# Two-layer modulated transformer with SSM, sliding-window and latent attention branches

A Trainium2 kernel in Tile, and a series of changes to it. Each change is traced through the code, then its result is given.

The kernel unrolls two layers in Python; in each one, activations pass a modulated norm, three token-mixing branches with gates, an output projection and a feed-forward block. Most products run as `mm3`, three TensorE matmuls over F32R high and low parts that `wsplit`, `hilo` and `norm` produce on ScalarE and VectorE. Modulation vectors for the first norm of layer 0 come from `mod_pe`, which multiplies by the weights on TensorE, transposes the two rows into a PSUM tile `tp`, copies `tp` into `mod[0]`, and finishes `mod[0]` and `gm` in `mod_end`. Activations live in one tag `u` of 74 SBUF slots, most weights in rings `raw`, `hi` and `lo`, and PSUM tiles in tags `"mm"`, `"s"` and `"t"` with 4, 2 and 2 slots. Tracked reads and writes order the engines, and a slot changes hands once the last reader of its tile is done.

## The inputs

The reference program's inputs, by name, type and shape:

~~~text
x: float32 [1, 256, 1024]
c: float32 [1, 1024]
ctx: float32 [1, 256, 1024]
c_ctx: float32 [1024]
w_mod: float32 [2, 1024, 6144]
b_mod: float32 [2, 6144]
norm1_g: float32 [2, 1024]
norm2_g: float32 [2, 1024]
w_in: float32 [2, 1024, 7904]
ssm_conv_w: float32 [2, 5, 1536]
ssm_conv_b: float32 [2, 1536]
ssm_dt_bias: float32 [2, 2, 16]
ssm_a_log: float32 [2, 2, 16]
ssm_d: float32 [2, 16]
ssm_norm_g: float32 [2, 1024]
swa_q_norm_g: float32 [2, 128]
swa_k_norm_g: float32 [2, 128]
swa_sink: float32 [2, 8]
mla_q_lat_g: float32 [2, 384]
mla_kv_lat_g: float32 [2, 256]
w_mla_uq: float32 [2, 384, 1536]
w_mla_ukv: float32 [2, 256, 2048]
mla_q_norm_g: float32 [2, 192]
mla_k_norm_g: float32 [2, 192]
w_p_ssm: float32 [2, 1024, 1024]
w_p_swa: float32 [2, 1024, 1024]
w_p_mla: float32 [2, 1024, 1024]
w_out: float32 [2, 1024, 1024]
w_ffn_in: float32 [2, 1024, 5632]
w_ffn_out: float32 [2, 2816, 1024]
~~~

## The kernel

This version passes the check below. Parts that the changes do not touch are left out, as marked.

~~~python
import math
from contextlib import ExitStack
from itertools import chain
import numpy as np
import concourse.bass as bass
import concourse.tile as tile
from concourse import mybir
F32 = mybir.dt.float32
F32R = mybir.dt.float32r
BF16 = mybir.dt.bfloat16
AF = mybir.ActivationFunctionType
ALU = mybir.AluOpType
AX = mybir.AxisListType
PSUM = bass.MemoryType.PSUM
DRAM = bass.MemoryType.DRAM
P = 128
D = 1024
KT = 8
SEQ = 256
CTX = 256
DEPTH = 2
EPS = 1e-6
HID = 2816
HT = HID // P
NH = 8
NSSM = 16
NEG = -1.0e30
SWA_SCALE = 128 ** -0.5
MLA_SCALE = 192 ** -0.5
WB = 1024
NU = 74
NRAW = 4
NHI = 3
AHEAD = 200
LAG = 1
R = (2, 4, 6)
F_MOD = (1.5, 0.1)
F_SSM = (6.0, 6.0)
F_SWA = (((5, 0), (4, 1.3)), ((5, 0), (4, 1.3)))
F_MLA = (((1.5, 2.6), (1.5, 2.6), (1.5, 2.6), (4.6, 0)), ((1.5, 2.6), (1.5, 2.6), (1.5, 2.6), (4.6, 0)))
def weave(main, *fills):
    acc = [0.0] * len(fills)
    for x in main:
        for i, fill in enumerate(fills):
            acc[i] += x[i] if isinstance(x, tuple) else x or 0
            while acc[i] > 0:
                c = next(fill, 1e9) or 0.3
                acc[i] -= abs(c)
                if c < 0:
                    break
def drain(gen):
    for _ in gen:
        pass
class Kern:
    def __init__(self, tc, nc, d, es):
        self.tc, self.nc, self.d, self.es = tc, nc, d, es
        self.n = 0
        self.c = es.enter_context(tc.tile_pool(name="const", bufs=1))
        self.lp = es.enter_context(tc.tile_pool(name="layer", bufs=1))
        self.sm = es.enter_context(tc.tile_pool(name="small", bufs=3))
        self.w = es.enter_context(tc.tile_pool(name="wts", bufs=2))
        self.u = es.enter_context(tc.tile_pool(name="units", bufs=NU))
        self.pp = es.enter_context(tc.tile_pool(name="psum", bufs=4, space=PSUM))
        self.dr = es.enter_context(tc.tile_pool(name="scr", bufs=1, space=DRAM))
    def nm(self, s):
        self.n += 1
        return f"{s}_{self.n}"
    def U(self, dt=F32, name="u"):
        return self.u.tile([P, 512], dt, tag="u", name=self.nm(name))
    def HL(self, name, n=512):
        if n == 512:
            return self.U(F32R, name + "h"), self.U(F32R, name + "l")
        t = self.U(F32R, name)
        return t[:, 0:256], t[:, 256:512]
    def S(self, shape, tag, dt=F32, bufs=None):
        return self.sm.tile(list(shape), dt, tag=tag, name=self.nm(tag), bufs=bufs)
    def PS(self, tag):
        return self.pp.tile([P, 512], F32, tag=tag, name=self.nm(tag), bufs={"mm": 4, "s": 2, "t": 2}[tag])
    def wraw(self, src, n):
        raw = self.w.tile([P, WB], F32, tag="raw", name=self.nm("raw"), bufs=NRAW)
        self.nc.sync.dma_start(raw[:, :n], src)
        return raw
    def wsplit(self, src, n):
        nc = self.nc
        raw = self.wraw(src, n)
        hi = self.w.tile([P, WB], F32R, tag="hi", name=self.nm("hi"), bufs=NHI)
        lo = self.w.tile([P, WB], F32R, tag="lo", name=self.nm("lo"), bufs=NHI)
        with self.tc.high_priority(AHEAD):
            nc.scalar.activation(hi[:, :n], raw[:, :n], AF.Copy)
            nc.vector.tensor_tensor(lo[:, :n], raw[:, :n], hi[:, :n].bitcast(F32), ALU.subtract)
        return hi, lo
    def mm3(self, out, a, b, start, stop):
        mm = self.nc.tensor.matmul
        mm(out, a[0], b[0], start=start, stop=False)
        mm(out, a[0], b[1], start=False, stop=False)
        mm(out, a[1], b[0], start=False, stop=stop)
    def hilo(self, hi, lo, src, scale=None):
        nc = self.nc
        if scale is None:
            nc.scalar.activation(hi, src, AF.Copy)
            nc.vector.tensor_tensor(lo, src, hi.bitcast(F32), ALU.subtract)
        else:
            nc.scalar.activation(hi, src, AF.Identity, scale=scale)
            nc.vector.scalar_tensor_tensor(lo, src, scale, hi.bitcast(F32), ALU.mult, ALU.subtract)
    def rsqrt(self, out, v):
        self.nc.gpsimd.tensor_tensor(out, v, self.mhalf[:, 0 : v.free_size()], ALU.pow)
    def setup(self):
        nc, d, c = self.nc, self.d, self.c
        def load(name, shape, pool=None, dt=F32, src=None):
            t = (pool or c).tile(list(shape), dt, name="c_" + name)
            nc.scalar.dma_start(t, d[name] if src is None else src)
            return t
        self.cT = load("cT", [P, KT, 2])
        self.crowd = [self.U(name="crow") for _ in range(2)]
        for j in range(2):
            nc.scalar.dma_start(self.crowd[j][0:2, :], d["crow"][:, j * 512 : j * 512 + 512])
        self.ident = load("ident", [P, P])
        self.ones = c.tile([P, P], F32, name="ones")
        nc.gpsimd.memset(self.ones, 1.0)
        self.mhalf = c.tile([P, 32], F32, name="mhalf")
        nc.gpsimd.memset(self.mhalf, -0.5)
        th = self.S([P, KT, 2], "cth")
        self.cs = c.tile([P, KT, 2], F32, name="cs")
        nc.scalar.activation(th, self.cT, AF.Tanh, scale=0.5)
        nc.vector.scalar_tensor_tensor(self.cs, th, 1.0, self.cT, ALU.add, ALU.mult)
        nc.vector.tensor_scalar(self.cs, self.cs, 0.5, None, ALU.mult)
        for t in self.crowd:
            th = self.U(name="cth")
            nc.scalar.activation(th[0:2, :], t[0:2, :], AF.Tanh, scale=0.5)
            nc.vector.scalar_tensor_tensor(t[0:2, :], th[0:2, :], 1.0, t[0:2, :], ALU.add, ALU.mult)
            nc.vector.tensor_scalar(t[0:2, :], t[0:2, :], 0.5, None, ALU.mult)
        self.mod = [c.tile([P, 48, 2], F32, name=f"mod{l}") for l in range(DEPTH)]
        self.gm = [[c.tile([P, KT, 2], F32, name=f"gm{l}{i}") for i in range(2)] for l in range(DEPTH)]
        x = self.load_x()
        self.bmod = load("b_mod", [P, DEPTH, 48])
        self.g1 = load("g1", [P, DEPTH, KT])
        self.g2 = load("g2", [P, DEPTH, KT])
        self.triu = load("triu", [P, P])
        self.tril = load("tril", [P, P])
        self.params(0)
        return x
    def masks(self):
        nc, c = self.nc, self.c
        self.identb = c.tile([P, P], BF16, name="identb")
        nc.vector.tensor_copy(self.identb, self.ident)
        self.maskb = c.tile([P, 2, P], BF16, name="maskb")
        nc.vector.tensor_scalar(self.maskb[:, 0, :], self.tril, -NEG, NEG, ALU.mult, ALU.add)
        nc.vector.tensor_scalar(self.maskb[:, 1, :], self.triu, -NEG, NEG, ALU.mult, ALU.add)
    def mod_pe(self, l, ch):
        nc = self.nc
        ps = [self.PS("mm")[0:2, :] for _ in range(2)]
        for k in range(KT):
            raw = self.wraw(self.d["w_mod"][l, ch, k], 1024)
            for j in range(2):
                nc.tensor.matmul(ps[j], self.cs[:, k, :], raw[:, j * 512 : j * 512 + 512], start=(k == 0), stop=(k == KT - 1))
            if k < KT - 1:
                yield
        tp = self.PS("t")
        for j in range(2):
            row = self.U(name="modr")[0:2, :]
            nc.scalar.activation(row, ps[j], AF.Copy)
            for m in range(4):
                o = 2 * (4 * j + m)
                nc.tensor.transpose(tp[:, o : o + 2], row[:, m * P : (m + 1) * P], self.ident[0:2, 0:2])
        o = self.mod[l][:, ch * 8 : ch * 8 + 8, :]
        nc.vector.tensor_copy(o, tp[:, 0:16].rearrange("p (m s) -> p m s", s=2))
        self.mod_end(l, ch)
        yield
    def mod_rows(self):
        nc = self.nc
        sel = self.c.tile([P, 2, P], F32, name="sel")
        self.crow = []
        for s in range(2):
            nc.vector.tensor_copy(sel[0:2, s, :], self.ident[0:2, s : s + 1].to_broadcast([2, P]))
            for j in range(2):
                ps = self.PS("s")
                nc.tensor.matmul(ps, sel[0:2, s, :], self.crowd[j][0:2, :], start=True, stop=True)
                t = self.U(name="crow")
                nc.scalar.activation(t, ps, AF.Copy)
                self.crow.append(t)
    def mod_dve(self, l, ch):
        nc = self.nc
        for m in range(8):
            raw = [self.U(name="mraw") for _ in range(2)]
            for j in range(2):
                nc.sync.dma_start(raw[j], self.d["w_modT"][l, ch, m][:, j * 512 : j * 512 + 512])
            for s in range(2):
                o = self.mod[l][:, ch * 8 + m, s : s + 1]
                for j in range(2):
                    junk = self.S([P, 512], "junk", dt=BF16, bufs=1)
                    nc.vector.tensor_tensor_reduce(junk, raw[j], self.crow[2 * s + j], 1.0,
                                                   o if j else 0.0, ALU.mult, ALU.add, o)
                if m == 7 and s == 1:
                    self.mod_end(l, ch)
                yield 1.0
    def mod_end(self, l, ch):
        nc = self.nc
        o = self.mod[l][:, ch * 8 : ch * 8 + 8, :]
        b = self.bmod[:, l, ch * 8 : ch * 8 + 8].unsqueeze(2).to_broadcast([P, 8, 2])
        nc.vector.tensor_tensor(o, o, b, ALU.add)
        if ch in (1, 4):
            g = (self.g1 if ch == 1 else self.g2)[:, l, :].unsqueeze(2).to_broadcast([P, KT, 2])
            gm = self.gm[l][0 if ch == 1 else 1]
            nc.vector.tensor_scalar(gm, o, 1.0, None, ALU.add)
            nc.vector.tensor_tensor(gm, gm, g, ALU.mult)
        elif ch in (2, 5):
            nc.vector.tensor_scalar(o, o, 0.5, None, ALU.mult)
    def norm(self, l, which, streams, x, accs, hs, rest=None):
        nc = self.nc
        gm = self.gm[l][which]
        sh = self.mod[l][:, which * 24 : which * 24 + 8, :]
        bcs, late = {}, []
        def stats(s):
            acc = accs[s]
            st = self.PS("t")
            for j in range(2):
                nc.tensor.matmul(st[:, j : j + 1], acc[:, j * P : (j + 1) * P], self.ones[:, 0:1], start=True, stop=True)
            v = self.S([P, 2], "nv")
            nc.vector.tensor_scalar(v, st[:, 0:2], 1.0 / D, EPS, ALU.mult, ALU.add)
            bcs[s] = self.S([P, 2], "nrs")
            self.rsqrt(bcs[s], v)
        def factor(s):
            dg = self.U(name="ndg")[:, 0:256]
            for j in range(2):
                nc.vector.tensor_scalar(dg[:, j * P : (j + 1) * P], self.ident, bcs[s][:, j : j + 1], None, ALU.mult)
            bcs[s] = self.PS("t")
            nc.tensor.matmul(bcs[s][:, 0:256], self.ones, dg, start=True, stop=True)
        def part(k, s):
            if k == len(hs):
                hs.append((self.U(F32R, "hh"), self.U(F32R, "hl")))
            c = slice(s * 256, s * 256 + 256)
            t = self.U(name="nt")[:, 0:256]
            nc.vector.scalar_tensor_tensor(t, x(k, s), gm[:, k, s : s + 1], bcs[s][:, 0:256], ALU.mult, ALU.mult)
            hi, lo = hs[k][0][:, c], hs[k][1][:, c]
            nc.scalar.activation(hi, t, AF.Identity, bias=sh[:, k, s : s + 1])
            late.append((lo, t, sh[:, k, s : s + 1], hi, (k, s)))
        if rest is None:
            for s in streams:
                stats(s)
            for s in streams:
                factor(s)
            todo = [(k, s) for k in range(KT) for s in streams]
        else:
            rest[0]()
            stats(0)
            rest[1]()
            factor(0)
            todo = [(k, s) for s in streams for k in range(KT)]
        for i, ks in enumerate(todo):
            part(*ks)
            if rest and i == R[0]:
                rest[2]()
            if rest and i == R[1]:
                stats(1)
            if rest and i == R[2]:
                factor(1)
            if len(late) > 1:
                yield self.norm_lo(*late.pop(0))
        yield self.norm_lo(*late.pop(0))
    def norm_lo(self, lo, t, sh, hi, ks):
        self.nc.vector.scalar_tensor_tensor(lo, t, sh, hi.bitcast(F32), ALU.add, ALU.subtract)
        return ks
    def sq_acc(self, accs, k, s, ap):
        nc = self.nc
        if k == 0:
            if s == 0:
                self.acc = self.U(name="acc")
            accs[s] = self.acc[:, s * 256 : s * 256 + 256]
            nc.scalar.activation(accs[s], ap, AF.Square)
        else:
            sq = self.U(name="nsq")[:, 0:256]
            nc.scalar.activation(sq, ap, AF.Square)
            nc.vector.tensor_tensor(accs[s], accs[s], sq, ALU.add)
    def lin_a(self, src, act, cols):
        ps = self.PS("mm")
        n = cols.stop - cols.start
        hi, lo = self.wsplit(src, 1024)
        for k in range(KT):
            w = slice(k * P, (k + 1) * P)
            self.mm3(ps[:, :n], (hi[:, w], lo[:, w]), (act[k][0][:, cols], act[k][1][:, cols]), k == 0, k == KT - 1)
        return ps[:, :n]
    def lin_as(self, srcs, act, cols):
        n = cols.stop - cols.start
        ws = [self.wsplit(src, 1024) for src in srcs]
        pss = [self.PS("mm")[:, :n] for _ in srcs]
        for k in range(KT):
            w = slice(k * P, (k + 1) * P)
            for ps, (hi, lo) in zip(pss, ws):
                self.mm3(ps, (hi[:, w], lo[:, w]), (act[k][0][:, cols], act[k][1][:, cols]), k == 0, k == KT - 1)
        return pss
    def lin_an(self, srcs, act, norm):
        ws = [self.wsplit(src, 1024) for src in srcs]
        pss = []
        for k, s in norm:
            if not pss:
                pss = [self.PS("mm") for _ in srcs]
            w, c = slice(k * P, (k + 1) * P), slice(s * 256, s * 256 + 256)
            for ps, (hi, lo) in zip(pss, ws):
                self.mm3(ps[:, c], (hi[:, w], lo[:, w]), (act[k][0][:, c], act[k][1][:, c]), k == 0, k == KT - 1)
        return pss
    def lin_b(self, blocks, act, n, tts, whole=False):
        pss = {tt: self.PS("mm") for tt in tts}
        k0, tot = 0, sum(b[1] for b in blocks)
        for src, nk in blocks:
            hi, lo = self.wsplit(src, nk * n)
            for tt in tts:
                for k in range(nk):
                    a = act[k0 + k]
                    c = slice(tt * P, (tt + 1) * P)
                    w = slice(k * n, (k + 1) * n)
                    self.mm3(pss[tt][:, :n], (a[0][:, c], a[1][:, c]), (hi[:, w], lo[:, w]),
                             k0 + k == 0, k0 + k == tot - 1)
            k0 += nk
            if not whole:
                yield len(tts) * nk * 3 * n / 2400
        return pss
    def lin_bn(self, blocks, act, n, norm):
        ws = [(*self.wsplit(src, nk * n), nk) for src, nk in blocks[:-1]]
        pss = []
        def mm(w, i, k, s):
            for tt in (2 * s, 2 * s + 1):
                c = slice(tt * P, (tt + 1) * P)
                w_ = slice(i * n, (i + 1) * n)
                self.mm3(pss[tt][:, :n], (act[k][0][:, c], act[k][1][:, c]), (w[0][:, w_], w[1][:, w_]), k == 0, k == KT - 1)
        k1 = KT - blocks[-1][1]
        for k, s in norm:
            if not pss:
                pss = [self.PS("mm") for _ in range(4)]
# ... lines 329 to 334 left out
            if k == 3 or k == 7:
                yield 0
        w = self.wsplit(blocks[-1][0], blocks[-1][1] * n)
        for s in (0, 1):
            for k in range(k1, KT):
                mm(w, k - k1, k, s)
        return pss
    def lin_t(self, ws, act, n, tt):
        ps = self.PS("mm")
        k0, tot = 0, sum(w[1] for w in ws)
        c = slice(tt * P, (tt + 1) * P)
        for (hi, lo), nk in ws:
            for k in range(nk):
                w = slice(k * n, (k + 1) * n)
                self.mm3(ps[:, :n], (act[k0][0][:, c], act[k0][1][:, c]), (hi[:, w], lo[:, w]), k0 == 0, k0 == tot - 1)
                k0 += 1
        return ps
    def params(self, l):
        nc, d, lp = self.nc, self.d, self.lp
        def load(name, shape):
            t = lp.tile(list(shape), F32, tag="p_" + name, name=self.nm("p_" + name))
            nc.scalar.dma_start(t, d[name][l])
            return t
# ... lines 358 to 363 left out
        a = lp.tile([P, 32], F32, tag="p_a", name=self.nm("a"))
# ... lines 365 to 367 left out
        ns = lp.tile([P, 8], F32, tag="p_ns", name=self.nm("ns"))
# ... lines 369 to 371 left out
    def tables(self, l):
# ... lines 373 to 380 left out
        for i in range(2):
            g = gr[:, 2 * P + i * 64 : 2 * P + (i + 1) * 64]
            gk = lp.tile([P, 64], F32, tag=f"p_gk{i}", name=self.nm("gk"))
            nc.vector.tensor_copy(gk, g)
            p["gkr"].append(gk)
            for key, src, w, g in (("rs", ropes, P, gr[:, i * P : (i + 1) * P]), ("rm", ropem, 64, g)):
                t = lp.tile([P, 2, 2, w], F32, tag=f"p_{key}{i}", name=self.nm(key))
                nc.vector.tensor_tensor(t[:, 0], src[:, 0], g.unsqueeze(1).to_broadcast([P, 2, w]), ALU.mult)
                v = lambda ap: ap.rearrange("p (a b f) -> p a b f", a=2, b=2)
                for b in range(2):
                    for tt in range(2):
                        nc.vector.tensor_tensor(v(t[:, 1, tt])[:, :, b], v(src[:, 1, tt])[:, :, b],
                                                v(g)[:, :, 1 - b], ALU.mult)
                p[key].append(t)
# ... lines 395 to 411 left out
        def blocks():
            for qts, sink, vt, scale, ys, split, fill in heads:
                hd = len(ys)
                ys.append(None)
                y = self.HL("y", n) if split else self.U(name="y")
                groups = {}
                for i, (score, kts, col) in enumerate(qts):
                    last = i == len(qts) - 1
                    end = last or qts[i + 1][2] // 2 != col // 2
                    fin = (lambda hd=hd, ys=ys, y=y: ys.__setitem__(hd, y)) if last else None
                    yield score, kts, col, sink, vt, y, groups, end, split, fin, scale, fill
# ... lines 423 to 476 left out
    def attend_pv(self, pts, kts, g, vt, y, split, fin):
        O = self.PS("mm")
        for i, k in enumerate(kts):
            c = slice((i % 2) * 256, (i % 2) * 256 + 256)
            self.mm3(O[:, 0:256], vt(k), (pts[i // 2][0][:, c], pts[i // 2][1][:, c]), i == 0, i == len(kts) - 1)
        c = slice(g * 256, g * 256 + 256)
        if split:
            self.hilo(y[0][:, c], y[1][:, c], O[:, 0:256])
        else:
            self.nc.scalar.activation(y[:, c], O[:, 0:256], AF.Copy)
        if fin:
            fin()
    def ssm_inproj(self, l, h, norm):
# ... lines 490 to 567 left out
        scr = self.scr = self.dr.tile([P, P], F32, tag="scr", name=self.nm("scr"))
# ... lines 569 to 576 left out
        def first(m):
            n = cols(m).stop
            ps = self.lin_a(self.d["w_xbc"][l, m], h, cols(m))
            x, v = xv[m] = self.U(name="cx"), self.U(name="cv")
            def out():
                nc.scalar.activation(x[:, :n], ps, AF.Copy)
                nc.scalar.activation(v[:, :n], ps, AF.Identity, scale=w[:, m, 2:3], bias=p["convb"][:, m : m + 1])
            return out
        def second(m):
            n = cols(m).stop
            x, v = xv[m]
            r3 = lambda t: t[:, :n].rearrange("p (s t) -> p s t", s=n // 256)
            for j in (0, 1, 3, 4):
                i, o = slice(max(0, j - 2), 256 + min(0, j - 2)), slice(max(0, 2 - j), 256 + min(0, 2 - j))
                nc.vector.scalar_tensor_tensor(r3(v)[:, :, o], r3(x)[:, :, i], w[:, m, j : j + 1], r3(v)[:, :, o], ALU.mult, ALU.add)
            t = th[m] = self.U(name="cth")
            nc.scalar.activation(t[:, :n], v[:, :n], AF.Tanh)
        def third(m):
            n = cols(m).stop
            t, v = th.pop(m), xv[m][1]
            nc.vector.scalar_tensor_tensor(v[:, :n], t[:, :n], 1.0, v[:, :n], ALU.add, ALU.mult)
            if m >= 10:
                self.cTt[m - 10] = v
            elif m >= 8:
                self.bT[m - 8] = v
# ... lines 602 to 633 left out
    def zproj(self, l, h, tts):
        nc = self.nc
        self.z = {}
        for g in range(2):
            pss = yield from self.lin_b([(self.d["w_z"][l, g, i], 2) for i in range(4)], h, 512, tts)
            for tt in tts:
                t = self.U(name="z")
                nc.scalar.activation(t, pss[tt], AF.Tanh, scale=0.5)
                nc.vector.scalar_tensor_tensor(t, t, 1.0, pss[tt], ALU.add, ALU.mult)
                self.z[tt, g] = t
# ... lines 644 to 654 left out
        def state_x(i):
            if i < len(chains):
                g, tt, dr, _, _ = chains[i]
                xd = xds[i] = self.U(name="xd")
                nc.gpsimd.tensor_tensor(v8(xd), v8(self.xs[tt, g]), b64(self.wd[:, tt, dr, hs(g)]), ALU.mult)
# ... lines 660 to 674 left out
        def loads(i):
            if i < len(steps):
                g, tt, q = steps[i]
                eb[i] = [self.U(name="ef"), self.U(name="eb")]
                for dr in range(2):
                    r0 = tt * 32 + dr * 16 + 8 * g + 4 * q
                    nc.sync.dma_start(e3(eb[i][dr]), self.scr[r0 : r0 + 4, :].partition_broadcast(P))
# ... lines 682 to 702 left out
        def second(i):
            g, tt, q = steps[i]
            e, cb = eb[i], tile_[g, tt]
            for j in range(4):
                hh = 8 * g + 4 * q + j
                sl = e[1][:, j * P : (j + 1) * P]
                nc.vector.scalar_tensor_tensor(sl, cb[:, 1], self.dt[:, tt, 1, hh : hh + 1], sl, ALU.mult, ALU.add)
            nc.vector.tensor_tensor(e[0], e[0], e[1], ALU.mult)
# ... lines 711 to 731 left out
        def fourth(i):
            g, tt, q = steps[i]
            if q == 1:
                for u in yos.pop((g, tt)):
                    nc.gpsimd.tensor_tensor(self.xs[tt, g], self.xs[tt, g], u, ALU.add)
        def fifth(i):
            g, tt, q = steps[i]
            if q == 1:
                z = self.z[tt, g]
                nc.vector.tensor_tensor(z, z, self.xs[tt, g], ALU.mult)
                sq = self.U(name="sq")
                nc.scalar.activation(sq, z, AF.Square, accum_out=ss[:, tt, g : g + 1])
# ... lines 744 to 871 left out
        def vt(k):
            o = slice((k % 2) * 256 + g * P, (k % 2) * 256 + g * P + P)
            return vh[k // 2][:, o], vl[k // 2][:, o]
        def score(i, tt):
            c = slice(tt * P, (tt + 1) * P)
            def f(ps, nk):
                k0 = 0 if tt < 2 else 256
                a = (qT[i][0][:, c], qT[i][1][:, c])
                self.mm3(ps[:, :nk], a, (kh[:, k0 : k0 + nk], kl[:, k0 : k0 + nk]), True, tt >= 2)
                if tt < 2:
                    o = slice((1 - tt) * P, (1 - tt) * P + P)
                    nc.tensor.matmul(ps[:, o], self.identb, self.maskb[:, tt, :], start=False, stop=True)
            return f
# ... lines 885 to 936 left out
    def mla_pair(self, l, hp, tts):
# ... lines 938 to 984 left out
        for j in range(2):
            ps = self.PS("t")
            for tt in range(4):
                nc.tensor.transpose(ps[:, tt * P : (tt + 1) * P],
                                    kr[tt // 2][:, (tt % 2) * 256 + j * P : (tt % 2) * 256 + j * P + P], self.ident)
            kh, kl = self.U(F32R, "kTh"), self.U(F32R, "kTl")
            self.hilo(kh, kl, ps, scale=p["gmla"][:, 1:2])
            kT.append((kh, kl))
            yield -0.9
# ... lines 994 to 1008 left out
        for j in range(2):
            ps = self.PS("t")
            for tt in tts:
                nc.tensor.transpose(ps[:, tt * P : (tt + 1) * P], qr[tt][:, j * P : (j + 1) * P], self.ident)
            a, b = self.HL("qT", n)
            self.hilo(a[:, :n], b[:, :n], ps[:, :n], scale=p["gmla"][:, 0:1])
            qT.append((a, b))
            yield 0.2 * nt
        for j in range(2):
            ps = self.PS("t")
            for tt in tts:
                nc.tensor.transpose(ps[:, tt * P : (tt + 1) * P], rot[tt][:, j].rearrange("p c w -> p (c w)"), self.ident)
            a = self.U(F32R, "qR")
            nc.scalar.activation(a[:, :n], ps[:, :n], AF.Copy)
# ... lines 1023 to 1026 left out
    def mla_heads(self, l, hp, tts):
# ... lines 1028 to 1030 left out
        def head(j):
            kh, kl = kT[j]
            def vt(k):
                o = slice((k % 2) * 256 + j * P, (k % 2) * 256 + j * P + P)
                return vh[k // 2][:, o], vl[k // 2][:, o]
            def score(tt):
                c = slice(tt * P, (tt + 1) * P)
                def f(ps, nk):
                    k0 = 0 if tt < 2 else 256
                    ks = slice(k0, k0 + nk)
                    self.mm3(ps[:, :nk], (qT[j][0][:, c], qT[j][1][:, c]), (kh[:, ks], kl[:, ks]), True, False)
                    nc.tensor.matmul(ps[:, :nk], qR[j][:, c], rh[:, ks], start=False, stop=False)
                    nc.tensor.matmul(ps[:, :nk], qR[j][0:64, c], rl[0:64, ks], start=False, stop=True)
                return f
            return [(score(tt), (0, 1, 2, 3) if tt < 2 else (2, 3), tt) for tt in tts], None, vt
        for j in range(2):
            yield head(j)
    def gates(self, l, b, h, cols, out):
        nc = self.nc
        n = cols.stop - cols.start
        for m in range(KT):
            ps = self.lin_a(self.d["w_g"][l, b * 8 + m], h, cols)
            if n == 512:
                t = self.U(name="gate")
                nc.scalar.activation(t, ps, AF.Tanh, scale=0.5)
                o = self.dr.tile([P, 512], F32, tag=f"gate{b}{m}", name=self.nm("gated"))
# ... lines 1057 to 1064 left out
            yield n / 100
    def fetch(self, src, name):
        if src.space != DRAM:
            return src
        t = self.U(name=name)
        self.nc.sync.dma_start(t, src)
        return t
    def branch(self, l, b, ys, gates, merged, cols):
        nc = self.nc
        n = cols.stop - cols.start
        ahead = self.lin_as([self.d["w_p"][l, b, m] for m in range(3)], ys, cols) if b == 2 else ()
        for m in range(KT):
            t = self.fetch(gates[m], "gt")
            mg = self.fetch(merged[m], "mg") if b else None
            ps = ahead[m] if m < len(ahead) else self.lin_a(self.d["w_p"][l, b, m], ys, cols)
            nc.vector.scalar_tensor_tensor(t, t, 1.0, ps, ALU.add, ALU.mult)
            if b:
                nc.gpsimd.tensor_tensor(t, t, mg, ALU.add)
            if b == 2:
                hi, lo = self.HL("mg", n)
                self.hilo(hi, lo, t)
                merged[m] = (hi, lo)
            elif n == 512:
                o = self.dr.tile([P, 512], F32, tag=f"merged{b}{m}", name=self.nm("mergedd"))
# ... lines 1089 to 1093 left out
    def split(self, ys, cols):
        out = []
        for y in ys:
            a, b = self.HL("ys", cols.stop)
            self.hilo(a[:, cols], b[:, cols], y[:, cols])
            out.append((a, b))
        return out
    def residual(self, l, ps, ch, m, src, dst, streams, accs):
        for s in streams:
            self.nc.vector.scalar_tensor_tensor(dst(m, s), ps[:, s * 256 : s * 256 + 256], self.mod[l][:, ch * 8 + m, s : s + 1],
                                                src(m, s), ALU.mult, ALU.add)
            if accs is not None:
                self.sq_acc(accs, m, s, dst(m, s))
    def load_x(self):
        xs = []
        for k in range(KT):
            t = self.U(name="x")
            self.nc.scalar.dma_start(t, self.d["xT"][:, k, :])
            xs.append(t)
        return lambda k, s=None: xs[k] if s is None else xs[k][:, s * 256 : s * 256 + 256]
    def layer(self, l, x, accs, rest):
        nc, d = self.nc, self.d
        last = l == DEPTH - 1
        cols = slice(0, 256) if last else slice(0, 512)
        n = cols.stop
        tts = range(2) if last else range(4)
        streams = (0,) if last else (0, 1)
        h = []
        norm = self.norm(l, 0, (0, 1), x, accs, h, rest)
        if rest is None:
            drain(norm)
            norm = None
        gt, merged = [[], [], []], [None] * KT
        gates = lambda b: self.gates(l, b, h, cols, gt[b])
        branch = lambda b, ys: self.branch(l, b, ys, gt[b], merged, cols)
        if l == 0:
            self.masks()
        post = chain(self.ssm_inproj(l, h, norm), self.tables(l))
        for _ in range(5):
            next(post)
        drain(self.ssm_conv(l, h, last, post))
        drain(post)
        fill = chain(self.zproj(l, h, tts), self.swa_kv(l, h), gates(0))
        weave(self.ssm_core(l, tts, F_SSM[l]), fill)
        drain(fill)
        q = [self.swa_q(l, h, g, tts) for g in range(2)]
        out = self.ssm_out(tts)
        for _ in zip(out, q[0]):
            pass
        drain(out)
        drain(q[0])
        for _ in range(5):
            next(q[1])
        ys = self.yssm
        self.pair, self.cqT = {}, None
        mod = iter(())
        if not last:
            self.mod_rows()
            mod = chain(*[self.mod_dve(0, ch) for ch in (2, 4, 3)])
        ysw, ym = [], []
        def branch1():
            while len(ysw) < NH or ysw[-1] is None:
                yield 0.3
            yield from branch(1, self.split(ysw, cols))
        def pairs():
            while self.cqT is None:
                yield -0.1
            for hp in range(4):
                yield from self.mla_pair(l, hp, tts)
        other = chain(branch(0, ys), q[1], self.mla_prep(l, h, tts), gates(1), gates(2), branch1())
        pairs = pairs()
        def heads():
            for g in range(2):
                while g not in self.qT:
                    next(other, None)
                for x in self.swa_heads(l, g, tts):
                    yield *x, SWA_SCALE, ysw, False, (*F_SWA[l][g], F_MOD[0])
            for hp in range(4):
                while self.cqT is None:
                    next(other, None)
                while hp not in self.pair:
                    next(pairs, None)
                for x in self.mla_heads(l, hp, tts):
                    yield *x, MLA_SCALE, ym, True, (*F_MLA[l][hp], F_MOD[1])
        weave(self.attend(heads(), n), other, pairs, mod)
        drain(other)
        drain(mod)
        drain(branch(2, ym))
        mg = merged
        if l == 0:
            x = self.load_x()
        accs = {}
        ahead = self.lin_as([d["w_o"][l, m] for m in range(3)], mg, cols)
        for m in range(KT if last else KT - 2):
            ps = ahead[m] if m < 3 else self.lin_a(d["w_o"][l, m], mg, cols)
            self.residual(l, ps, 2, m, x, x, streams, accs)
            if m == 4 and not last:
                self.mod_rows()
        rest = None
        if not last:
            ms = (KT - 2, KT - 1)
            ws = [self.wsplit(d["w_o"][l, m], 1024) for m in ms]
            pss = [self.PS("mm") for _ in ms]
            def mm(i, s):
                c = slice(s * 256, s * 256 + 256)
                for k in range(KT):
                    w = slice(k * P, (k + 1) * P)
                    self.mm3(pss[i][:, c], [v[:, w] for v in ws[i]], (mg[k][0][:, c], mg[k][1][:, c]), k == 0, k == KT - 1)
            xa, acca = x, accs
            res = lambda i, s: self.residual(l, pss[i], 2, ms[i], xa, xa, (s,), acca)
            for i in range(2):
# ... lines 1205 to 1208 left out
        if not last:
            mod = chain(self.mod_dve(0, 5), *[self.mod_dve(1, ch) for ch in range(6)])
        h = []
        norm = self.norm(l, 1, streams, x, accs, h, rest)
        acts = []
        if last:
            drain(norm)
            ahead = self.lin_as([d["w_fi"][l, j] for j in range(3)], h, cols)
        else:
            ahead = self.lin_an([d["w_fi"][l, j] for j in range(3)], h, norm)
        lin = lambda j: ahead[j] if j < 3 else self.lin_a(d["w_fi"][l, j], h, cols)
        for i in range(HT):
            ps = lin(2 * i)
# ... lines 1222 to 1226 left out
            a, b = self.HL("act", n)
            self.hilo(a[:, :n], b[:, :n], t[:, :n])
            acts.append((a, b))
            for _ in range(4):
                next(mod, None)
        if not last:
            self.params(l + 1)
        xo, accs = x, None
        if l == 0:
            xl = [[self.U(name="xl") for _ in range(4)] for _ in range(2)]
            xo = lambda k, s: xl[s][k // 2][:, (k % 2) * 256 : (k % 2) * 256 + 256]
            accs = {}
        def ws(m):
            for k0, nk in ((0, 8), (8, 8), (16, 6)):
                hi, lo = self.wsplit(d["w_fo"][l, m][:, k0 * P : (k0 + nk) * P], nk * P)
                for k in range(nk):
                    yield hi[:, k * P : (k + 1) * P], lo[:, k * P : (k + 1) * P]
        def mm(ps, w, k, c):
            self.mm3(ps[:, c], w, (acts[k][0][:, c], acts[k][1][:, c]), k == 0, k == HT - 1)
        for m in range(KT if last else KT - 1):
            ps = self.PS("mm")
            for k, w in enumerate(ws(m)):
                mm(ps, w, k, cols)
            self.residual(l, ps, 5, m, x, xo, streams, accs)
            for _ in range(4):
                next(mod, None)
        if last:
            return xo, accs, None
        drain(mod)
        ps, ws = self.PS("mm"), list(ws(KT - 1))
        c = slice(0, 256), slice(256, 512)
        for k, w in enumerate(ws):
            mm(ps, w, k, c[0])
        res = lambda s: self.residual(l, ps, 5, KT - 1, x, xo, (s,), accs)
        res(0)
        part = lambda a, b: lambda: [mm(ps, ws[k], k, c[1]) for k in range(a, b)]
        return xo, accs, (part(0, 10), part(10, HT), lambda: res(1))
    def run(self):
        x = self.setup()
        accs = {}
        for k in range(KT):
            t = self.U(name="nsq")
            if k == 0:
                self.acc = t
            self.nc.scalar.activation(t, x(k), AF.Square)
            if k:
                self.nc.vector.tensor_tensor(self.acc, self.acc, t, ALU.add)
        accs = [self.acc[:, s * 256 : s * 256 + 256] for s in range(2)]
        drain(self.mod_pe(0, 1))
        drain(self.mod_pe(0, 0))
        rest = None
        for l in range(DEPTH):
            x, accs, rest = self.layer(l, x, accs, rest)
        for k in range(KT):
            self.nc.sync.dma_start(self.d["out"][:, k, :], x(k, 0))
def trace(tc, nc, d):
    with ExitStack() as es:
        Kern(tc, nc, d, es).run()
def pack(i):
    f = np.float32
    L = DEPTH
    ca = np.ascontiguousarray
    o = {}
    def part(v, *lead):
        return ca(np.moveaxis(v.reshape(*lead, -1, P), -1, -2))
    def wa(w):
        n, k, m = w.shape
        return ca(w.reshape(n, k // P, P, m // P, P).transpose(0, 3, 2, 1, 4)).reshape(n, m // P, P, -1)
    def wb(w, nk):
        n, k, m = w.shape
        return ca(w.reshape(n, k // (P * nk), nk, P, m).transpose(0, 1, 3, 2, 4)).reshape(n, k // (P * nk), P, nk * m)
    xc = np.concatenate([i["x"][0], i["ctx"][0]], axis=0)
    o["xT"] = ca(xc.T.reshape(KT, P, 512).transpose(1, 0, 2))
    o["cT"] = ca(np.stack([i["c"][0], i["c_ctx"]], axis=-1).reshape(KT, P, 2).transpose(1, 0, 2))
    o["w_mod"] = ca(i["w_mod"][0:1, :, 0 : 2 * D].reshape(1, KT, P, 2, D).transpose(0, 3, 1, 2, 4))
    o["w_modT"] = ca(i["w_mod"].transpose(0, 2, 1)).reshape(L, 6, 8, P, D)
    o["crow"] = ca(np.stack([i["c"][0], i["c_ctx"]]))
    o["b_mod"] = ca(part(i["b_mod"], L).transpose(1, 0, 2))
# ... lines 1305 to 1336 left out
    def rope(w):
        n = w // 4
        inv = (np.float32(10000.0) ** (-np.arange(n, dtype=f) / np.float32(n))).astype(f)
        t = np.arange(SEQ)
        ang = np.stack([(t // 64).astype(f)[:, None] * inv, (t % 64).astype(f)[:, None] * inv], axis=1)
        c, s = np.cos(ang).astype(f), np.sin(ang).astype(f)
        return np.stack([c, c], axis=2).reshape(SEQ, w), np.stack([-s, s], axis=2).reshape(SEQ, w)
# ... lines 1344 to 1351 left out
def kernel(**inputs):
    import concourse.bacc as _bacc
    from concourse.bass_utils import run_bass_kernel_spmd as _run
    arrays = pack({k: np.asarray(v) for k, v in inputs.items()})
    nc = _bacc.Bacc("TRN2", target_bir_lowering=False, num_devices=1)
    d = {k: nc.dram_tensor("in_" + k, a.shape, mybir.dt.from_np(a.dtype), kind="ExternalInput").ap() for k, a in arrays.items()}
    d["out"] = nc.dram_tensor("out_0", (P, KT, 256), F32, kind="ExternalOutput").ap()
    with tile.TileContext(nc) as tc:
        trace(tc, nc, d)
    r = _run(nc, [{"in_" + k: a for k, a in arrays.items()}], core_ids=[0])
    got = r.results[0]["out_0"]
    return np.ascontiguousarray(got.transpose(2, 1, 0).reshape(1, SEQ, D))
~~~

## The check

Each version is built for the chip and then run in the instruction-level simulator with its race detector on. The run must end, and the outputs must be finite and agree with the reference within bounds. A version can fail by a data race (a PSUM bank conflict among them), a semaphore race, a deadlock, NaN or inf, wrong values, a read of memory that it has not written, or a refusal by the build. The simulator fills memory that was never written with NaN and refuses most reads of bytes that still belong to an earlier tile. Tile gives a tile its slot at its first write; tiles of one tag take their slots in the order in which the code first writes them, while other ready work may be reordered; a deadlock over slots is found when the kernel is built.

## Change 1, to the kernel above

~~~diff
--- before.py
+++ after.py
@@ -80,12 +80,12 @@
         raw = self.w.tile([P, WB], F32, tag="raw", name=self.nm("raw"), bufs=NRAW)
         self.nc.sync.dma_start(raw[:, :n], src)
         return raw
-    def wsplit(self, src, n):
+    def wsplit(self, src, n, ahead=AHEAD):
         nc = self.nc
         raw = self.wraw(src, n)
         hi = self.w.tile([P, WB], F32R, tag="hi", name=self.nm("hi"), bufs=NHI)
         lo = self.w.tile([P, WB], F32R, tag="lo", name=self.nm("lo"), bufs=NHI)
-        with self.tc.high_priority(AHEAD):
+        with self.tc.high_priority(ahead):
             nc.scalar.activation(hi[:, :n], raw[:, :n], AF.Copy)
             nc.vector.tensor_tensor(lo[:, :n], raw[:, :n], hi[:, :n].bitcast(F32), ALU.subtract)
         return hi, lo
@@ -124,6 +124,9 @@
         nc.scalar.activation(th, self.cT, AF.Tanh, scale=0.5)
         nc.vector.scalar_tensor_tensor(self.cs, th, 1.0, self.cT, ALU.add, ALU.mult)
         nc.vector.tensor_scalar(self.cs, self.cs, 0.5, None, ALU.mult)
+        t = self.U(F32R, "csr")
+        self.csr = [t[:, i * 16 : i * 16 + 16].rearrange("p (k s) -> p k s", s=2) for i in range(2)]
+        self.hilo(*self.csr, self.cs)
         for t in self.crowd:
             th = self.U(name="cth")
             nc.scalar.activation(th[0:2, :], t[0:2, :], AF.Tanh, scale=0.5)
@@ -150,12 +153,13 @@
         nc = self.nc
         ps = [self.PS("mm")[0:2, :] for _ in range(2)]
         for k in range(KT):
-            raw = self.wraw(self.d["w_mod"][l, ch, k], 1024)
+            hi, lo = self.wsplit(self.d["w_mod"][l, ch, k], 1024, 10)
             for j in range(2):
-                nc.tensor.matmul(ps[j], self.cs[:, k, :], raw[:, j * 512 : j * 512 + 512], start=(k == 0), stop=(k == KT - 1))
+                w = slice(j * 512, j * 512 + 512)
+                self.mm3(ps[j], [v[:, k, :] for v in self.csr], (hi[:, w], lo[:, w]), k == 0, k == KT - 1)
             if k < KT - 1:
                 yield
-        tp = self.PS("t")
+        tp = self.PS("s")
         for j in range(2):
             row = self.U(name="modr")[0:2, :]
             nc.scalar.activation(row, ps[j], AF.Copy)
@@ -239,6 +243,8 @@
                 stats(s)
             for s in streams:
                 factor(s)
+            if l == 0:
+                yield
             todo = [(k, s) for k in range(KT) for s in streams]
         else:
             rest[0]()
@@ -1121,6 +1127,8 @@
         h = []
         norm = self.norm(l, 0, (0, 1), x, accs, h, rest)
         if rest is None:
+            next(norm)
+            drain(self.mod_pe(0, 0))
             drain(norm)
             norm = None
         gt, merged = [[], [], []], [None] * KT
@@ -1263,8 +1271,7 @@
         return xo, accs, (part(0, 10), part(10, HT), lambda: res(1))
     def run(self):
         x = self.setup()
-        accs = {}
-        for k in range(KT):
+        for k, _ in enumerate(self.mod_pe(0, 1)):
             t = self.U(name="nsq")
             if k == 0:
                 self.acc = t
@@ -1272,8 +1279,6 @@
             if k:
                 self.nc.vector.tensor_tensor(self.acc, self.acc, t, ALU.add)
         accs = [self.acc[:, s * 256 : s * 256 + 256] for s in range(2)]
-        drain(self.mod_pe(0, 1))
-        drain(self.mod_pe(0, 0))
         rest = None
         for l in range(DEPTH):
             x, accs, rest = self.layer(l, x, accs, rest)
~~~

The change splits the `mod_pe` operands into F32R high and low parts, moves `tp` to tag `"s"`, interleaves `mod_pe(0, 1)` with the squares, and runs `mod_pe(0, 0)` at a new yield in `norm`. Two things are to be checked: whether every tile of `mod_pe(0, 0)` can get a slot while `bcs` is live, and whether `acc`, `gm` and the shift are complete before their readers.

`stats` and `factor` write four tiles of tag `"t"`. Each `st` is free once `v` is computed, so at the new `yield` the two `"t"` slots belong to `bcs[0]` and `bcs[1]`, whose readers are the 16 `part` calls still to come. `mod_pe(0, 0)` asks for two of four `"mm"` tiles, for `raw`, `hi` and `lo` tiles that its own splits and `mm3` calls free, for two `modr` rows of `u`, and for `tp` of tag `"s"`. The `tp` of `mod_pe(0, 1)` is freed by its `tensor_copy`. No tile of this run asks for `"t"`, so none waits on a `part`.

`mod_pe` yields for `k` = 0 to 6 and once after `mod_end`: eight times. The loop therefore squares `x(0)` to `x(7)` into `self.acc` before `stats` reads it. `mod_end(0, 1)` writes `gm[0][0]` before the eighth yield. `drain(self.mod_pe(0, 0))` copies the shift into `mod[0]` and adds its bias before `drain(norm)` issues the first `part`. Every reader of `acc`, `gm` and `sh` follows its writer.

Verdict: it passes the check.

Result: the version passed the check.

## Change 2, on top of change 1

~~~diff
--- before.py
+++ after.py
@@ -80,12 +80,12 @@
         raw = self.w.tile([P, WB], F32, tag="raw", name=self.nm("raw"), bufs=NRAW)
         self.nc.sync.dma_start(raw[:, :n], src)
         return raw
-    def wsplit(self, src, n, ahead=AHEAD):
+    def wsplit(self, src, n):
         nc = self.nc
         raw = self.wraw(src, n)
         hi = self.w.tile([P, WB], F32R, tag="hi", name=self.nm("hi"), bufs=NHI)
         lo = self.w.tile([P, WB], F32R, tag="lo", name=self.nm("lo"), bufs=NHI)
-        with self.tc.high_priority(ahead):
+        with self.tc.high_priority(AHEAD):
             nc.scalar.activation(hi[:, :n], raw[:, :n], AF.Copy)
             nc.vector.tensor_tensor(lo[:, :n], raw[:, :n], hi[:, :n].bitcast(F32), ALU.subtract)
         return hi, lo
@@ -124,8 +124,7 @@
         nc.scalar.activation(th, self.cT, AF.Tanh, scale=0.5)
         nc.vector.scalar_tensor_tensor(self.cs, th, 1.0, self.cT, ALU.add, ALU.mult)
         nc.vector.tensor_scalar(self.cs, self.cs, 0.5, None, ALU.mult)
-        t = self.U(F32R, "csr")
-        self.csr = [t[:, i * 16 : i * 16 + 16].rearrange("p (k s) -> p k s", s=2) for i in range(2)]
+        self.csr = [c.tile([P, KT, 2], F32R, name=f"csr{i}") for i in range(2)]
         self.hilo(*self.csr, self.cs)
         for t in self.crowd:
             th = self.U(name="cth")
@@ -153,7 +152,7 @@
         nc = self.nc
         ps = [self.PS("mm")[0:2, :] for _ in range(2)]
         for k in range(KT):
-            hi, lo = self.wsplit(self.d["w_mod"][l, ch, k], 1024, 10)
+            hi, lo = self.wsplit(self.d["w_mod"][l, ch, k], 1024)
             for j in range(2):
                 w = slice(j * 512, j * 512 + 512)
                 self.mm3(ps[j], [v[:, k, :] for v in self.csr], (hi[:, w], lo[:, w]), k == 0, k == KT - 1)
~~~

The change places the two `csr` parts in their own tiles of the `const` pool instead of one `u` tile, and splits the `mod_pe` weights at priority `AHEAD` instead of 10. Two things are to be checked: whether the `raw`, `hi` and `lo` slots still turn over with these splits raised by `AHEAD`, and whether `csr` is written in full before `mm3` reads it and stays intact through `mod_pe(0, 0)`.

Each split takes one slot of `raw`, `hi` and `lo`, out of 4, 3 and 3. `raw` has two readers, the `AF.Copy` and the subtraction. `hi` is read by the subtraction and four matmuls, `lo` by two. Those six matmuls need only `csr`, this split and `ps`, two of four `"mm"` slots; none needs a later split. `high_priority(AHEAD)` raises the two splitting instructions, but the tiles of a tag are still first written in code order. So split `k + 3` takes its `hi` and `lo` when the matmuls of step `k` are done, and the slots turn over. In the run at the early `yield`, `tp` is of tag `"s"`, so the two `"t"` slots held by `bcs` stop nothing.

`csr0` and `csr1` are two names in the `const` pool, each with its own slot and the shape `[P, KT, 2]` of `cs`. `hilo` writes all of the first from `cs`, then all of the second from both. The tracked reads place every `mm3` after these writes. No printed line writes either tile again, so both stay intact through `mod_pe(0, 0)`.

Verdict: it passes the check.

Result: the version passed the check.

## Change 3, on top of change 2

~~~diff
--- before.py
+++ after.py
@@ -158,7 +158,7 @@
                 self.mm3(ps[j], [v[:, k, :] for v in self.csr], (hi[:, w], lo[:, w]), k == 0, k == KT - 1)
             if k < KT - 1:
                 yield
-        tp = self.PS("s")
+        tp = self.PS("t")
         for j in range(2):
             row = self.U(name="modr")[0:2, :]
             nc.scalar.activation(row, ps[j], AF.Copy)
@@ -1278,6 +1278,8 @@
             if k:
                 self.nc.vector.tensor_tensor(self.acc, self.acc, t, ALU.add)
         accs = [self.acc[:, s * 256 : s * 256 + 256] for s in range(2)]
+        drain(self.mod_pe(0, 1))
+        drain(self.mod_pe(0, 0))
         rest = None
         for l in range(DEPTH):
             x, accs, rest = self.layer(l, x, accs, rest)
~~~

The change returns `tp` in `mod_pe` to tag `"t"` and adds full runs of `mod_pe(0, 1)` and `mod_pe(0, 0)` in `run`, keeping the earlier calls. Two things are to be checked: whether the repeated runs leave the same values in `mod[0]` and `gm`, and whether `tp` of the run inside `layer` can get a `"t"` slot given the remaining readers of `bcs`.

`mod_pe` computes the same sums from the same `csr` and weights each time. Its `tensor_copy` overwrites eight columns of `mod[0]` before `mod_end` adds the bias once, and `gm` is recomputed from `o` by an overwriting `tensor_scalar`. The repeated runs leave equal values. The three runs in `run` also free each `tp` at its copy, before `stats` asks for `"t"`.

In `layer`, `next(norm)` stops at the yield after `factor`. The two `"t"` slots then hold `bcs[0]` and `bcs[1]`, each with eight `part` readers to come. The transposes of `mod_pe(0, 0)` now need a `"t"` slot for `tp`, and the copy into `mod[0]` follows them. `part(0, 0)` can write its `nt`, but its `hi` activation reads `sh` and waits for that copy. This activation first-writes `hh` for `k` = 0, and the `nt` of `part(0, 1)` comes behind it in the code order of tag `u`.

So `bcs[0]` keeps seven readers and `bcs[1]` eight. Neither slot is released, `tp` is never written, and the shift that `hh` waits for never comes: the circle is closed.

Verdict: it deadlocks.

Result: the version deadlocked.

~~~text
DeadlockException: Deadlock detected!
Tile sel_8604 (needed by I-8605, InstTensorCopy from kernel.py::177) is waiting for a slot of tag 'sel' (without tag= or offset=, a tile's tag is its name) of pool 'const' (bufs=1); all of that tag's slots are held by sel_3406.
Tile p_convw_2574_11041 (needed by I-11042, InstDMACopy from kernel.py::361) is waiting for a slot of tag 'p_convw' of pool 'layer' (bufs=1); all of that tag's slots are held by p_convw_14_136.
Tile p_convb_2575_11043 (needed by I-11044, InstDMACopy from kernel.py::361) is waiting for a slot of tag 'p_convb' of pool 'layer' (bufs=1); all of that tag's slots are held by p_convb_15_138.
Tile p_rowp_2576_11045 (needed by I-11046, InstDMACopy from kernel.py::361) is waiting for a slot of tag 'p_rowp' of pool 'layer' (bufs=1); all of that tag's slots are held by p_rowp_16_140.
[cut]
~~~

## Change 4, on top of change 1

~~~diff
--- before.py
+++ after.py
@@ -243,8 +243,6 @@
                 stats(s)
             for s in streams:
                 factor(s)
-            if l == 0:
-                yield
             todo = [(k, s) for k in range(KT) for s in streams]
         else:
             rest[0]()
@@ -1279,6 +1277,8 @@
             if k:
                 self.nc.vector.tensor_tensor(self.acc, self.acc, t, ALU.add)
         accs = [self.acc[:, s * 256 : s * 256 + 256] for s in range(2)]
+        drain(self.mod_pe(0, 1))
+        drain(self.mod_pe(0, 0))
         rest = None
         for l in range(DEPTH):
             x, accs, rest = self.layer(l, x, accs, rest)
~~~

The change removes the early yield from `norm` and adds full runs of `mod_pe(0, 1)` and `mod_pe(0, 0)` in `run`, keeping the earlier calls. Two things are to be checked: whether the parts of `norm` issued before and after the repeated `mod_pe(0, 0)` read the same shift from `mod[0]`, and whether that run's tiles can get slots while `bcs` and the first `nt` tiles are live.

`run` now writes `mod[0][:, 0:8, :]` through its own `mod_pe(0, 0)` before `layer` starts. `next(norm)` goes on to the first yield inside the loop: `part(0, 0)`, `part(0, 1)` and the first `norm_lo` read that shift. The repeated run takes the same `csr` and weights through the same matmul sequence, its `tensor_copy` overwrites, and `mod_end` adds the bias once, so it stores the same values. The copy is ordered after the earlier reads, and the next `norm_lo` and later `part` calls after the bias add. The `lo` of `part(0, 1)` thus subtracts a `hi` made with an equal shift.

While it runs, `bcs[0]` and `bcs[1]` hold both `"t"` slots. The run asks for two of four `"mm"` slots, `raw`, `hi` and `lo` slots that its own steps free, two `modr` rows, and a `tp` of tag `"s"`, whose earlier holders are freed by their copies. In `u`, eight `x` tiles, two `crowd`, `csr`, `acc`, `hh`, `hl`, two `ndg`, two `nt` and two rows make 20 of 74. Nothing it needs waits on a later `part`.

Verdict: it passes the check.

Result: the version passed the check.

## Change 5, to the kernel above

~~~diff
--- before.py
+++ after.py
@@ -1263,8 +1263,7 @@
         return xo, accs, (part(0, 10), part(10, HT), lambda: res(1))
     def run(self):
         x = self.setup()
-        accs = {}
-        for k in range(KT):
+        for k, _ in enumerate(self.mod_pe(0, 1)):
             t = self.U(name="nsq")
             if k == 0:
                 self.acc = t
~~~

The change drives the loop of squares in `run` from the yields of `mod_pe(0, 1)` and keeps the later full runs of `mod_pe(0, 1)` and `mod_pe(0, 0)`. Two things are to be checked: whether `mod_pe` yields exactly `KT` times, so that `acc` sums all eight blocks of `x`, and whether the second `mod_pe(0, 1)` leaves the right values in `mod[0]` and `gm`.

`mod_pe` runs `k` from 0 to 7 and yields under `if k < KT - 1:`, which is seven times, then once more after `self.mod_end(l, ch)`. `enumerate` therefore gives `k` = 0 to 7, and the body squares `x(0)` into `self.acc` and adds seven more squares. All eight blocks are summed before `accs` is built. The deleted `accs = {}` had no reader, since the name is assigned again after the loop.

The second `mod_pe(0, 1)` opens its sums with `start=(k == 0)`. The Trainium skill, in "PSUM — Partial Sum Buffer", states that the flagged first matmul overwrites its output, so no earlier sum is added. `tensor_copy` then overwrites `mod[0][:, 8:16, :]`, `mod_end` adds the bias once, and the `gm` tile is written afresh as `o` plus 1.0 and multiplied by `g1`. The values equal those of the first run. Three `tp` tiles pass through the two `"t"` slots, each freed by its copy before `stats` needs one, and `norm` is drained only after both `gm` and the shift are written.

Verdict: it passes the check.

Result: the version passed the check.

## Change 6, on top of change 5

~~~diff
--- before.py
+++ after.py
@@ -1121,6 +1121,8 @@
         h = []
         norm = self.norm(l, 0, (0, 1), x, accs, h, rest)
         if rest is None:
+            next(norm)
+            drain(self.mod_pe(0, 0))
             drain(norm)
             norm = None
         gt, merged = [[], [], []], [None] * KT
~~~

The change advances `norm` to its first yield in layer 0, runs `mod_pe(0, 0)` again there, and then drains the rest of `norm`. Two things are to be checked: whether rewriting the shift in `mod[0]` between the parts of `norm` leaves each `hi` and `lo` pair consistent, and whether the new `tp` can get a `"t"` slot given the reads of `bcs` still to come.

At its first yield `norm` has issued `part(0, 0)`, `part(0, 1)` and the `norm_lo` of the first. The added run recomputes the shift from the same `cs` and weights, overwrites it by `tensor_copy` and adds the bias once. The `hi` of `part(0, 1)` and its later `lo` thus use equal shifts, and no pair would differ in value. The order does matter: every later read of `sh` now follows the copy out of the new `tp`.

That `tp` is of tag `"t"`, with two slots, held by `bcs[0]` and `bcs[1]`. Each has seven reads to come, one per `part` for `k` = 1 to 7. `part(1, 0)` can write its `nt`, which leaves `bcs[0]` six. Its `hi` activation, the first write of the `u` tile `hh` for `k` = 1, reads `sh` and waits for the copy.

The `nt` of `part(1, 1)` is first-written after that `hh` in code order, so `bcs[1]` keeps seven readers. No `"t"` slot comes free, the transposes into `tp` cannot start, the copy waits for them, and `hh` waits for the copy. The build meets a deadlock.

Verdict: it deadlocks.

Result: the version deadlocked.

~~~text
DeadlockException: Deadlock detected!
Tile sel_8344 (needed by I-8345, InstTensorCopy from kernel.py::174) is waiting for a slot of tag 'sel' (without tag= or offset=, a tile's tag is its name) of pool 'const' (bufs=1); all of that tag's slots are held by sel_3146.
Tile p_convw_2510_10781 (needed by I-10782, InstDMACopy from kernel.py::356) is waiting for a slot of tag 'p_convw' of pool 'layer' (bufs=1); all of that tag's slots are held by p_convw_14_132.
Tile p_convb_2511_10783 (needed by I-10784, InstDMACopy from kernel.py::356) is waiting for a slot of tag 'p_convb' of pool 'layer' (bufs=1); all of that tag's slots are held by p_convb_15_134.
Tile p_rowp_2512_10785 (needed by I-10786, InstDMACopy from kernel.py::356) is waiting for a slot of tag 'p_rowp' of pool 'layer' (bufs=1); all of that tag's slots are held by p_rowp_16_136.
[cut]
~~~
